# A change to a kernel

A Trainium2 kernel in raw Bass. Each change is traced through the code before it is run; then its result is given, and at the end why.

## The inputs

From the reference program:

~~~python
D_MODEL = 1024
BATCH = 1
SEQ = 512
DEPTH = 1
NSA_HEADS = 16
NSA_KV_GROUPS = 2
NSA_HEADS_PER_GROUP = NSA_HEADS // NSA_KV_GROUPS
NSA_HEAD_DIM = 64
CMP_BLOCK = 32
CMP_STRIDE = 16
CMP_HIDDEN = 256
SLC_BLOCK = 64
SLC_TOPN = 16
WINDOW = 512
Q_BLOCK = 128
ROPE_THETA = 500000.0
ROPE_DIM = NSA_HEAD_DIM // 4
FORCED_SCORE = 1.0e4
RET_HEADS = 8
RET_KEY_DIM = 64
RET_VAL_DIM = 128
RET_CHUNK = 128
RET_ROPE_THETA = 10000.0
D_FF = 2816
EPS = 1e-6
GN_EPS = 1e-5
NEG_INF = -1e30
NSA_Q_W = NSA_HEADS * NSA_HEAD_DIM
NSA_KV_W = NSA_KV_GROUPS * NSA_HEAD_DIM
NSA_GATE_W = 3 * NSA_HEADS
RET_QK_W = RET_HEADS * RET_KEY_DIM
RET_V_W = RET_HEADS * RET_VAL_DIM
IN_WIDTHS = (NSA_Q_W, NSA_KV_W, NSA_KV_W, NSA_KV_W, NSA_KV_W, NSA_KV_W, NSA_KV_W,
             NSA_GATE_W, RET_QK_W, RET_QK_W, RET_V_W, RET_V_W, 2 * D_MODEL)
D_IN = sum(IN_WIDTHS)
CHUNK = 64
D_MIX = D_MODEL
DIFF_HEADS = 4
DIFF_QK_DIM = 64
DIFF_V_DIM = 2 * DIFF_QK_DIM
DIFF_WIDTH = DIFF_HEADS * DIFF_V_DIM
def setup_inputs(seed=0):
    out = dict(first_inputs(seed))
    for name, value in second_inputs(seed + 1).items():
        if name != "x":
            out[name + "_2"] = value
    return out
def setup_inputs(seed=0):
    import zlib
    import numpy as np
    out = dict(_drawn_inputs(seed))
    spreads = {}
    factors = {'ffn1_norm': 5.458,
     'mix_norm': 4.074,
     'cmp_pos_emb': 3.727,
     'ret_gn_gain': 8.0,
     'ffn2_norm': 7.522,
     'final_norm': 2.933,
     'rel_bias_2': 3.162,
     'ada_b_2': 4.879,
     'norm_g_2': 3.673,
     'diff_q_norm_2': 8.0,
     'diff_k_norm_2': 8.0,
     'diff_lambda_2': 5.944,
     'diff_sub_norm_2': 4.576,
     'mla_q_a_norm_2': 8.0,
     'mla_kv_a_norm_2': 8.0,
     'w_uq_2': 3.551,
     'w_uk_2': 3.914,
     'mla_q_norm_2': 8.0,
     'mla_k_norm_2': 8.0}
    for name, (base, spread) in spreads.items():
        noise = np.random.default_rng([zlib.crc32(name.encode()), seed]).standard_normal(out[name].shape)
        drawn = base * np.exp(spread * noise) if base else spread * noise
        out[name] = __import__('jax').numpy.asarray(drawn.astype(out[name].dtype))
    for name, factor in factors.items():
        out[name] = (out[name] * factor).astype(out[name].dtype)
    return out
~~~

## The kernel

This version passes the check below. Parts that the changes do not touch are left out, as marked.

~~~python
from contextlib import ExitStack
import math
import numpy as np
import concourse.bass as bass
from concourse import mybir
F32 = mybir.dt.float32
F32R = mybir.dt.float32r
BF16 = mybir.dt.bfloat16
I32 = mybir.dt.int32
ALU = mybir.AluOpType
ACT = mybir.ActivationFunctionType
AX = mybir.AxisListType.X
P = 128
S = 512
D = 1024
KD = D // P
NT = S // P
# ... lines 18 to 23 left out
HEADS = 16
GROUPS = 2
DH = 64
NCMP = (S - 32) // 16 + 1
NCP = 32
NROW = 2 * NCP
RH = 8
SCALE = DH ** -0.5
# ... lines 32 to 52 left out
G_C, G_ADAB, G_MOD, G_EPS, G_GNEPS, G_MISC, G_RST = 64, 72, 96, 124, 125, 126, 132
# ... lines 54 to 56 left out
def constants():
# ... lines 58 to 85 left out
    for rep in range(4):
        for i, b in enumerate(STEP_BUCKET):
# ... lines 88 to 95 left out
    decay = np.where(d[None] >= 0, np.exp(np.maximum(d, 0)[None] * lg[:, None, None]), 0.0) * SCALE
    return c, decay.astype(np.float32)
def build(nc, A, out):
    ctx = ExitStack()
    with ctx:
        ctx.enter_context(nc.allow_non_contiguous_dma(reason="short vectors of one number a feature"))
        names = {}
        def sem(name):
            if name not in names:
                names[name] = ctx.enter_context(nc.semaphore(name))
            return names[name]
        base = [16512]
        def at(name, shape, dt, offset=None):
            size = int(np.prod(shape[1:])) * 4
            if offset is None:
                offset = base[0]
                base[0] += (size + 31) // 32 * 32
            assert offset + size <= 229344, (name, offset + size)
# ... lines 114 to 120 stand in the diff
        xg = at("xg", [P, KD, S], F32, base[0] - KD * S * 4)
        w_raw = [at(f"w_raw{i}", [P, 2048], F32) for i in range(2)]
        w_hi = [at(f"w_hi{i}", [P, 2048], F32R) for i in range(2)]
        w_lo = [at(f"w_lo{i}", [P, 2048], F32R) for i in range(2)]
# ... lines 125 to 142 left out
        swapped = [at(f"swapped{i}", [P, S], F32, ARENA + kb * KB) for i, kb in enumerate((94, 27, 90, 32))]
# ... lines 144 to 153 left out
        qT = at("qT", [P, KD, S], F32, N0)
        kv_c = at("kv_c", [P, 2, S], F32, N0 + 16 * KB)
        kv_s = at("kv_s", [P, 2, S], F32, N0 + 20 * KB)
        kz = at("kz", [P, 2, GROUPS, S], F32, N0 + 24 * KB)
        mask = at("mask", [P, S], F32, N0 + 32 * KB)
        vtok = at("vtok", [P, NT, 256], F32, N0 + 40 * KB)
        gates = at("gates", [P, NT, 48], F32, N0 + 44 * KB)
        T3 = at("T3", [P, 2, 16, NROW], F32, ARENA)
        w1 = at("w1", [P, 16, 256], F32, ARENA + 8 * KB + 256)
        w1v = [at(f"w1v{i}", [P, n, 256], F32, o) for i, (n, o) in enumerate(((8, ARENA + 84 * KB), (4, ARENA + 80 * KB), (4, N0 + 34 * KB)))]
# ... lines 164 to 177 left out
        Pm = [at(f"Pm{i}", [P, 2, S], F32, ARENA + (80 + 4 * i) * KB) for i in range(2)]
        PTm = [at(f"PTm{i}", [P, 2, S], F32, ARENA + (88 + 4 * i) * KB) for i in range(2)]
# ... lines 180 to 234 left out
        bias = at("bias", [P, NT, S], F32, ARENA + 40 * KB)
# ... lines 236 to 249 left out
        bank = [ctx.enter_context(nc.psum_tensor(f"bank{i}", [P, S], F32)) for i in range(8)]
# ... lines 251 to 317 left out
        q_hi = [part(f"q_hi{h}", kb) for h, kb in enumerate((24, 40, WH, WL))]
        k_hi = [part(f"k_hi{h}", kb) for h, kb in enumerate((26, 42, WH + 2, WL + 2))]
        q_rope = [part(f"q_rope{h}", kb) for h, kb in enumerate((28, 44, WH + 4, WL + 4))]
        kp_hi = [part(f"kp_hi{h}", kb) for h, kb in enumerate((30, 56, WH + 6, WL + 6))]
        KP_AT = (48, 50, 58, 94)
        kp = [part(f"kp{h}", kb, F32) for h, kb in enumerate(KP_AT)]
        kp_lo = [part(f"kp_lo{h}", kb) for h, kb in enumerate(KP_AT)]
# ... lines 325 to 327 left out
        for i, name in enumerate(names_in_order):
# ... lines 329 to 333 left out
        for s, (parts, kt, w) in enumerate(slabs):
# ... lines 335 to 358 left out
        pair_units = lambda hp, ts: [(hp, t, br) for t in ts for br in range(2)]
        second = pair_units(1, (3, 2, 1, 0))
        UNITS = pair_units(0, range(NT))
        UNITS += second[:2]
        for t in range(NT):
# ... lines 364 to 371 stand in the diff
        FULL_AT = {COMPRESSED: 0}
        for hp in range(1, 8):
            FULL_AT[max(u for u in range(U0) if UNITS[u][0] == hp)] = hp
        swap_buf = lambda r: swapped[r % 2 if r < 10 else r % 2 * 2 if r < 18 else 0 if r < 20 else 3]
        swap_of = lambda j: j if j < 10 else j - 1
        swap_used = {**{r: r - 1 for r in range(2, 10)}, **{r: r for r in range(12, 19)}, 19: 20}
        attended = lambda u: u + 1 - sum(1 for w in UNITS[:u + 1] if w[0] is None)
        @block.sync
        def _(sp):
            def load(dst, src, name):
                sp.dma_start(dst, src).then_inc(sem(name), 16)
# ... lines 383 to 388 left out
            for i in range(10):
                src = qT[:, i, :] if i < 8 else kv_s[:, i - 8, :]
# ... lines 391 to 396 left out
            def swap_halves(src, half, evacuated):
                r = count.get("swaps", 0)
                count["swaps"] = r + 1
                sp.wait_ge(acc_free, evacuated)
                if r in swap_used:
                    sp.wait_ge(sem("rope_done"), swap_used[r])
                for b in (0, 64):
                    for o in (0, half):
                        sp.dma_start(swap_buf(r)[b + o:b + o + half, :], src[b + half - o:b + 2 * half - o, :]).then_inc(sem(f"swap_landed{r % 2}"), 16)
            load(cst[:, 0:2 * P], A["consts"][:, 0:2 * P], "ident_landed")
            load_x(0)
            for s, (parts, kt, w) in enumerate(slabs):
# ... lines 409 to 419 left out
                if s >= 2:
                    sp.wait_ge(s_hi, s - 1)
                    sp.wait_ge(s_lo, s - 1)
                v = slab_view(w_raw[s % 2], s)
                for k0, k1, c0, c1, src in parts:
# ... lines 425 to 427 left out
                    sp.dma_start(dst, src).then_inc(s_raw[s % 2], 16)
                for tile in early.get(s - 3, []):
                    swap_halves(*tile)
                if 3 <= s < 19:
                    i = s - 3
                    if i >= 3:
                        sp.wait_ge(sem("ada_used"), i - 2)
                    load(ada_w[i % 3][:, :], wa[:, i // 2, 1536 * (i % 2):1536 * (i % 2) + 1536], f"ada_landed{i % 3}")
                if s == first_slab["qk"] + 1:
                    sp.wait_ge(acc_full, first_acc["qk"])
                    load(pos_tok[:, :], A["cmp_pos_emb"][0].rearrange("(c j) d -> c (j d)", j=2), "pos_tok_landed")
                    load(w1[:, :, :], A["cmp_k_w1"][0].rearrange("(c p) n -> p c n", p=P), "cmp_landed")
                    for i, n2 in enumerate(("cmp_k_w2", "cmp_v_w2")):
                        for dup in range(2):
                            load(w2[:, i, :, 64 * dup:64 * dup + 64], A[n2][0].rearrange("(c p) n -> p c n", p=P), "cmp_landed")
                if s == first_slab["qk"] + 3:
                    sp.wait_ge(sem("rs_ready"), 2)
# ... lines 445 to 448 left out
                        c0 += n
                if s == first_slab["zg"] + 1:
                    for i in range(2):
                        sp.wait_ge(sem(f"bias_stored{i}"), 128)
                    for h in range(4):
                        for t in range(NT):
                            if h:
                                sp.wait_ge(sem("nm_ready"), 80 + 4 * h - 3 + t)
                            else:
                                sp.wait_ge(sem("s_full"), U0 + 8)
                            load(bias[:, t, :], bias_dram[h, t * P:(t + 1) * P, :], f"bias_landed{t}")
                if s == first_slab["ffn1_up1"] + 3:
                    sp.wait_ge(sem("ada_used"), 16)
                    for i in range(2):
                        load(gate_b[32 * i:32 * i + 1, :], A["ada_b_2"][0:1, 2 * D + S * i:2 * D + S * i + S], "gate_b_landed")
                if s == first_slab["ffn1_down1"] + 4:
                    sp.wait_ge(sem("mod_rows_ready"), 3)
                    for j in range(6):
                        q = 32 * (j % 4)
                        load(mod_dram[j * S:(j + 1) * S].rearrange("(o n) -> o n", o=1), mod_rows[j // 4][q:q + 1, :], "mod_stored")
                if s == first_slab["ffn1_down1"] + 6:
# ... lines 470 to 476 stand in the diff
                        if pair < 2:
                            sp.wait_ge(sem("o_free"), 8)
                        else:
                            sp.wait_ge(sem("r_m"), 8 * (pair - 1))
                        for h in (2 * pair, 2 * pair + 1):
                            load(dec[h % 4], A["decay"][h], f"dec_landed{h % 4}")
                if s == first_slab["ffn2_up0"] + 2:
                    sp.wait_ge(acc_full, first_acc["ffn2_up0"])
# ... lines 485 to 487 left out
            for i in range(2 * NT):
                cols, t = slice(i // NT * 512, i // NT * 512 + 512), i % NT
                sp.wait_ge(sem("osb_ready"), i + 1)
                sp.dma_start(out[0, t * P:(t + 1) * P, cols], osb[:, t, cols]).then_inc(sem("out_stored"), 16)
            sp.wait_ge(sem("out_stored"), 32 * NT)
        @block.gpsimd
# ... lines 494 to 503 stand in the diff
            pool.wait_ge(sem("hidden_ready"), 1)
            for i in range(16):
                t = i % 4
                pool.wait_ge(sem(f"bias_landed{t}"), 16 * (i // 4 + 1))
                pool.tensor_add(bias[:, t, :], bias[:, t, :], hidden[t]).then_inc(sem("bias_ready"), 1)
        count = {}
        def tick(ins, name):
            ins.then_inc(sem(name), 1)
            count[name] = count.get(name, 0) + 1
            return count[name]
        UNITS2 = [(kind, h, t) for kind in (1, 0) for h in range(4) for t in range(NT)]
# ... lines 515 to 523 left out
        def _(act):
# ... lines 525 to 545 left out
            def square(n, k):
# ... lines 547 to 549 left out
                if n == 3:
                    if k > 1:
                        act.wait_ge(sem("sqg_added"), max(1, k - 2))
                    act.activation(sqg[k % 2][:, :], x[:, k, :], ACT.Square, scale=col[:, G_ROOT + k:G_ROOT + k + 1]).then_inc(sem("nsqg"), 1)
                act.activation((sq_w if n == 2 else sq)[k % 2][:, :], x[:, k, :], ACT.Square).then_inc(sem("nsq"), 1)
                if n == 3:
                    act.activation(xg[:, k, :], x[:, k, :], ACT.Copy, scale=col[:, G_OUT + k:G_OUT + k + 1]).then_inc(sem("xg_ready"), 1)
            def high(n, k):
                act.wait_ge(acc_free, first_acc[("xT", "ffn1_down1", "wout")[n]] + k + 1)
                g = (G_F1, G_MIX, G_F2)[n] + k
                act.activation(h_hi[:, k, :], x[:, k, :], ACT.Copy, scale=col[:, g:g + 1]).then_inc(sem("h_hi_ready"), 1)
# ... lines 561 to 570 left out
            def deviation(n):
# ... lines 572 to 574 left out
                act.activation((std, std, std_w, rsf)[n][:, :], bank[5][:, :], ACT.Sqrt, bias=col[:, G_EPS:G_EPS + 1], scale=1.0 / D).then_inc(sem("nstd"), 1)
            def big_norm(n):
# ... lines 577 to 581 left out
                else:
                    act.wait_ge(sem("gmm"), 1)
                    act.activation(std[:, :], bank[4][:, :], ACT.Sqrt, bias=col[:, G_EPS2:G_EPS2 + 1], scale=1.0 / D).then_inc(sem("token_std"), 1)
# ... lines 585 to 591 left out
            def norm_square(src):
# ... lines 593 to 595 left out
                tick(act.activation(nsq[q % 4][:, :], src, ACT.Square), "ssq")
            def norm_sqrt(sums, batch, parts, scale):
# ... lines 598 to 600 left out
                ins = act.activation(std[parts, :], bank[5][parts, :], ACT.Sqrt, bias=col[parts, G_EPS:G_EPS + 1], scale=scale)
                tick(ins, "sstd")
# ... lines 603 to 610 left out
            for k in range(4, KD):
                act.wait_ge(sem("x_full"), k - 3)
                act.activation(h_hi[:, k, :], bank[k][:, :], ACT.Copy, scale=col[:, G_F1 + k:G_F1 + k + 1]).then_inc(sem("h_hi_ready"), 1)
# ... lines 614 to 616 left out
            for t in range(NT):
                act.activation(xsq[:, :], xin[:, t, :], ACT.Square, accum_out=xstat[:, 0, t:t + 1]).then_inc(sem("x_sums"), 1)
                act.wait_ge(sem("x_sums"), t + 1)
            act.activation(xstat[:, 1, :], xstat[:, 0, :], ACT.Sqrt, bias=col[:, G_EPS:G_EPS + 1], scale=1.0 / D).then_inc(sem("nstd"), 1)
            act.wait_ge(sem("cols_ready"), 2)
            act.activation(sc_f[:, :], col[:, G_C:G_C + KD], ACT.Silu).then_inc(sem("c_silu"), 1)
            def ffn(f, n):
                def gate(i, a):
                    if f == "ffn2" and a < first_acc["ffn2_down0"]:
                        prepare(i)
                    if i % 2 == 0:
                        m = count.get("act_gate", 0)
                        act.wait_ge(acc_free, a + 1)
                        tick(act.activation(silu[m % 2][:, :], silu[m % 2][:, :], ACT.Silu), "act_gate")
# ... lines 631 to 644 left out
            def signs(i):
# ... lines 646 to 648 left out
                act.activation(step_of(i)[:, :], posb, ACT.Sign, bias=tsig[:, b:b + 1]).then_inc(sem("sign_ready"), 1)
            def prepare(i):
                if i == 7:
                    act.wait_ge(sem("lam_sum"), 1)
                    act.activation(lamt[:, 2:4], bank[7][:, 0:2], ACT.Exp).then_inc(sem("lam_exp"), 1)
# ... lines 654 to 663 left out
            def vg(i, a):
                act.wait_ge(sem("rst_ready"), 1)
                act.wait_ge(acc_full, a + 1)
                act.activation(gates[:, i, :], bank[a % 4][:, 256:304], ACT.Sigmoid, scale=col[:, G_RST + i:G_RST + i + 1]).then_inc(sem("gates_ready"), 1)
            each_slab("vg", vg, 2)
            def exps(u, b, n, maps, scale):
                act.wait_ge(sem("nm_ready"), attended(u))
                if u >= 2:
                    act.wait_ge(sem("pt_full"), u - 1)
# ... lines 673 to 681 stand in the diff
                if u >= 2:
                    act.wait_ge(sem("pv_done"), attended(u - 2))
                for i in range(maps):
                    last = act.activation(PTm[u % 2][:, i, 0:n], bank[4 + i][:, 0:n], ACT.Copy)
                last.then_inc(sem("pt_evac"), 1)
# ... lines 687 to 693 stand in the diff
                act.activation(seen, seen, ACT.Exp, scale=SCALE).then_inc(sem("p_exp"), 1)
# ... lines 695 to 701 stand in the diff
            exps1(0)
            for u in range(U0):
                if u + 1 < U0:
                    exps1(u + 1)
                evac1(u)
                if u == 2:
                    act.wait_ge(sem("gelu_in"), 1)
                    act.activation(gl[1][:, :], gl[0][:, :], ACT.Tanh, scale=0.7978845608028654).then_inc(sem("gelu_tanh"), 1)
# ... lines 710 to 716 left out
            def value_rows(i, a):
# ... lines 718 to 722 left out
                for e in range(2):
                    ins = act.activation(rv[:, t, s * 256 + e * P:s * 256 + e * P + P], bank[a % 4][:, e * P:e * P + P], ACT.Copy,
                                         scale=col[:, G_RST + t:G_RST + t + 1], accum_out=rsum[:, t, e:e + 1])
# ... lines 726 to 729 left out
            def rg(i, a):
# ... lines 731 to 735 left out
                if i == 1:
                    act.wait_ge(sem("r_sums"), 1)
                    act.activation(rstd[:, :], bank[4][:, :], ACT.Sqrt, bias=col[:, G_GNEPS:G_GNEPS + 1], scale=1.0 / P).then_inc(sem("r_std"), 1)
# ... lines 739 to 751 left out
            def bias_out(t):
# ... lines 753 to 755 left out
                act.activation(bout[t % 2][:, :], bank[6 + t % 2][:, :], ACT.Copy, scale=1.0 / SCALE).then_inc(sem("bias_out"), 1)
# ... lines 757 to 820 left out
                act.activation(q_rope[h][own, :], qm[own, 4 + h // 2, :], ACT.Copy).then_inc(sem("head_hi"), 1)
                act.activation(kp_hi[h], kp[h], ACT.Copy).then_inc(sem("head_hi"), 1)
            def diff_values(i, a):
                if i == 0:
# ... lines 825 to 831 stand in the diff
                act.activation(dv[:, t, s * 256:(s + 1) * 256], bank[a % 4][:, 0:256], ACT.Copy, scale=col[:, G_RST + t:G_RST + t + 1]).then_inc(acc_free, 1)
                if i == 4:
                    for b in range(2):
                        act.wait_ge(sem(f"bias_stored{b}"), 128)
# ... lines 836 to 838 left out
            each_slab("cq", latent, 2, 1)
            each_slab("dqa", latent_squares, 2)
            each_slab("uq", key_squares, 6)
            each_slab("dkb", query_squares, 2)
# ... lines 843 to 849 stand in the diff
                p1 = Pm[u % 2][:, 1, :]
                act.wait_ge(sem("sum_ready"), attended(u))
                act.activation(p1, p1, ACT.Copy, scale=mstat[:, u % 2, 7:8]).then_inc(sem("map1_ready"), 1)
            for v in range(len(UNITS2)):
# ... lines 854 to 860 stand in the diff
                    high_parts(2 + v // 2)
                if v >= 5 and v % 4 == 1:
                    head_out(v // 4 - 1)
            head_out(7)
# ... lines 865 to 879 left out
        def _(pe):
# ... lines 881 to 894 left out
            def mm3(o, l, r, first, last):
                pe.matmul(o, l[0], r[0], start=first, stop=False)
                pe.matmul(o, l[0], r[1], start=False, stop=False)
                return pe.matmul(o, l[1], r[0], start=False, stop=last)
# ... lines 899 to 910 left out
            def first_tiles(wh, wl, places, src, ready, between=None):
# ... lines 912 to 915 left out
                for k in range(KD):
# ... lines 917 to 919 left out
                    for i, (k0, cols) in enumerate(places):
# ... lines 921 to 940 left out
            def norm_sum(weights, quarter, start, stop, again=False):
# ... lines 942 to 945 left out
                if not again:
                    tick(ins, "smm")
            def widen(batch, quarter, row, n=1):
# ... lines 949 to 955 left out
                if n == 1:
                    c = 32 * (quarter % 2) + row
                    tick(pe.matmul(wide_bank(j)[:, :], pick[:, c:c + 1].to_broadcast([P, P]), rs_rows[quarter // 2][:, :], start=True, stop=True), "wide_full")
# ... lines 959 to 962 left out
                tick(ins, "wide_full")
# ... lines 964 to 1074 left out
            def compress(c, first=False, last=False):
                for i in range(2):
                    w = w1[:, c, :] if i == 0 else w1v[0][:, c, :] if c < 8 else w1v[c // 4 - 1][:, c % 4, :]
                    ins = pe.matmul(bank[7][64 * i:64 * i + NROW, 0:256], T3[:, i, c, :], w, start=first, stop=last)
# ... lines 1079 to 1093 left out
            def scores(u):
                hp, t, br = UNITS[u]
                if u >= 2:
                    pe.wait_ge(sem("p_exp"), u - 1)
                if hp is None:
                    pe.wait_ge(sem("rope_done"), 11)
                    for m in range(8):
                        ins = pe.matmul(bank[2 * (u % 2)][:, 2 * m * NCP:2 * (m + 1) * NCP], qT[:, m, t * P:(t + 1) * P],
                                        kcz[:, :, m // 4, :], start=True, stop=True)
# ... lines 1103 to 1112 stand in the diff
                if u:
                    pe.wait_ge(sem("pt_evac"), u)
                for i in range(maps):
                    if i:
                        pe.wait_ge(sem("p1_ready"), attended(u))
                    for b in range(blocks):
                        ins = pe.transpose(bank[4 + i][:, b * P:(b + 1) * P], Pm[u % 2][:, i, b * P:(b + 1) * P], ident)
                ins.then_inc(sem("pt_full"), 1)
# ... lines 1121 to 1127 stand in the diff
                for j in range(4):
                    ins = pe.transpose(bank[4][:, j * P:(j + 1) * P], sc[t % 2][:, 4 * j:4 * j + 4, :], ident)
                ins.then_inc(sem("pt_full"), 1)
            def values(u):
                hp, t, br = UNITS[u]
# ... lines 1133 to 1145 stand in the diff
                    if hp == 0:
                        pe.wait_ge(sem("pt_evac"), u + 1)
                    for t in range(NT):
                        for e in range(2):
                            h = 2 * hp + e
                            ins = pe.matmul(place(e, t), vcz[:, h % 4, hp // 4, :], pTc[:, t, h // 4, :], start=False, stop=t == NT - 1)
# ... lines 1152 to 1161 left out
            for u in range(U0):
                if u + 2 < U0:
# ... lines 1164 to 1167 left out
                if u < 2:
                    for c in (12 + 2 * u, 13 + 2 * u):
                        ins = compress(c, last=c == 15)
# ... lines 1171 to 1179 left out
            values(U0 - 1)
# ... lines 1181 to 1244 left out
            for m in range(KD):
                for i, src in enumerate(((a_hi, a_lo), (r_hi, r_lo))):
# ... lines 1247 to 1360 left out
            def scores2(v):
                kind, h, t = UNITS2[v]
                u, q = U0 + v, slice(UNITS2[v][2] * P, UNITS2[v][2] * P + P)
# ... lines 1364 to 1382 left out
            def values2(v):
# ... lines 1384 to 1391 left out
                ins.then_inc(sem("pv_done"), 1)
# ... lines 1393 to 1410 left out
            pe.wait_ge(sem("pt_evac"), U0 + len(UNITS2))
# ... lines 1412 to 1453 left out
        def _(dve):
            def done(ins, name="dve_seq"):
                dve.wait_ge(sem(name), tick(ins, name))
# ... lines 1457 to 1492 left out
            def add_square(n, k):
                s_, t_ = (sq_w, sqsum_w) if n == 2 else (sq, sqsum)
# ... lines 1495 to 1591 left out
            def modulate(i):
# ... lines 1593 to 1596 left out
                if i >= 2:
                    dve.wait_ge(sem("ada_used"), i - 1)
                    tick(dve.scalar_tensor_tensor(half, ada_w[i % 3][:, :], sc_f[:, i // 2:i // 2 + 1], half, ALU.mult, ALU.add), "ada_used")
                else:
                    tick(dve.tensor_scalar(half, ada_w[i % 3][:, :], sc_f[:, 0:1], None, ALU.mult), "ada_used")
            def prepare(m):
# ... lines 1603 to 1610 left out
                if m == 1:
# ... lines 1612 to 1615 left out
                    done(dve.tensor_scalar(lim, lim, 64.0, None, ALU.add))
                if m == 2:
                    a0, a1, a2, a3 = (z[:, :] for z in ang)
                    done(dve.tensor_scalar(a0, posb, cst[:, C_MISC + 1:C_MISC + 2], None, ALU.mult))
                    done(dve.tensor_scalar(a1, a0, 1.0 / (2 * math.pi), None, ALU.mult))
                    done(dve.tensor_scalar(a1, a1, 12582912.0, None, ALU.add))
                    done(dve.tensor_scalar(a1, a1, 12582912.0, None, ALU.subtract))
                    for part in TURN:
                        done(dve.scalar_tensor_tensor(a0, a1, -part, a0, ALU.mult, ALU.add))
                    done(dve.tensor_scalar(a1, a0, math.pi / 2, None, ALU.add))
                    done(dve.tensor_scalar(a2, a1, math.pi, -2 * math.pi, ALU.is_gt, ALU.mult))
# ... lines 1627 to 1630 left out
                if m == 3:
                    for q in range(4):
                        r = slice(32 * q, 32 * q + 32)
                        done(dve.tensor_scalar(thr[r, :], posb[r, q:S:4], cst[r, C_MISC:C_MISC + 1], None, ALU.add))
                if m == 4:
                    dve.wait_ge(sem("dcol_full"), 1)
                    done(dve.tensor_copy(dcol[:, :], bank[4][:, 0:4]))
                    done(dve.tensor_scalar(dsig[:, :], bank[4][:, 0:4], 0.5, None, ALU.mult))
                    for q in range(4):
                        r = slice(32 * q, 32 * q + 1)
                        done(dve.scalar_tensor_tensor(dsig[r, :], bank[4][r, 4:8], 0.5, dsig[r, :], ALU.mult, ALU.add))
                    done(dve.memset(wf[:, :], 0.0))
                    done(dve.memset(wsig[:, :], 0.0))
                    done(dve.tensor_scalar(tsig[:, :], thr[:, :], -1.0, 0.5, ALU.mult, ALU.add))
# ... lines 1645 to 1648 left out
                    for i, w in enumerate((wf, wsig)):
# ... lines 1650 to 1654 left out
                if m == 6:
                    done(dve.tensor_mul(col[:, G_ROOT:G_ROOT + KD], col[:, G_FIN:G_FIN + KD], col[:, G_FIN:G_FIN + KD]))
                    done(dve.tensor_scalar(col[:, G_ROOT:G_ROOT + KD], col[:, G_ROOT:G_ROOT + KD], EPS, None, ALU.add), "root_in")
                    done(dve.tensor_mul(col[:, G_OUT:G_OUT + KD], col[:, G_FIN:G_FIN + KD], col[:, G_MOD + 8:G_MOD + 16]), "gain_out")
                    done(dve.memset(col[:, G_EPS2:G_EPS2 + 1], EPS * EPS), "gain_out")
                if m == 5:
# ... lines 1661 to 1663 left out
                    done(dve.tensor_scalar(col[:, G_SUB:G_SUB + 1], col[:, G_SUB:G_SUB + 1], 1.0 - LAM_INIT, None, ALU.mult))
            step_at = [8]
            def steps(i):
# ... lines 1667 to 1669 left out
                tick(dve.tensor_scalar(step_of(i)[:, :], posb, thr[:, b:b + 1], None, ALU.is_ge), "step_ready")
# ... lines 1671 to 1675 left out
            def ffn(f, n):
                for half in range(2):
# ... lines 1678 to 1692 left out
                    if f == "ffn1" and half:
                        dve.wait_ge(sem("ada_full"), 1)
                        dve.wait_ge(sem("gate_b_landed"), 32)
                        tick(dve.tensor_copy(mod_rows[0][:, :], bank[7][:, :]), "mod_rows_ready")
                        for q in (0, 32):
                            tick(dve.tensor_add(mod_rows[1][q:q + 1, :], bank[6][q:q + 1, :], gate_b[q:q + 1, :]), "mod_rows_ready")
                    for m in range(KD):
                        free(dve.scalar_tensor_tensor(x[:, m, :], take()[:, :], 0.5, x[:, m, :], ALU.mult, ALU.add))
# ... lines 1701 to 1717 left out
            def rope_key(i):
                rope(kv_s[:, i, :], cosN, sinN,
                     [(kz[64 * e:64 * e + 64, i, g, :], (64 * g, 64 * g + 64)) for g in range(GROUPS) for e in range(2)])
            for j in range(12):
                scale_tile((qT[:, j, :] if j < 8 else (kv_c, kv_s)[(j - 8) // 2][:, j % 2, :]))
# ... lines 1723 to 1728 left out
                if j == 5:
                    dve.wait_ge(sem("mod_full"), 1)
                    done(dve.tensor_add(col[:, G_MOD:G_MOD + 16], bank[7][:, 32:48], col[:, G_ADAB:G_ADAB + 16]))
                    done(dve.scalar_tensor_tensor(col[:, G_MOD + 8:G_MOD + 16], col[:, G_MOD + 8:G_MOD + 16], 1.0, col[:, G_N2:G_N2 + 8], ALU.add, ALU.mult), "mod_ready")
                if 1 <= j <= 8:
                    rope(qT[:, j - 1, :], cosN, sinN, [(qT[:, j - 1, :], (0, P))])
# ... lines 1735 to 1739 left out
                if j >= 8 and j < 10:
                    i = j - 8
                    for g in range(GROUPS):
                        for odd in range(2):
                            q = slice(64 * g, 64 * g + 64)
                            tokens = kv_c[q, i, :].rearrange("p (n c two) -> p two c n", c=8, two=2)[:, odd, :, :]
                            for late in range(2):
                                blocks = T3[64 * odd:64 * odd + 64, i, 8 * late:8 * late + 8, NCP * g:NCP * g + NCMP]
                                place = posT[q, odd, 8 * late:8 * late + 8].unsqueeze(2).to_broadcast([64, 8, NCMP])
                                tick(dve.tensor_add(blocks, tokens[:, :, late:late + NCMP], place), "T3_ready")
                    if i:
                        tick(dve.memset(T3[:, :, :, NCMP:NROW:NCP], 0.0), "T3_ready")
# ... lines 1752 to 1754 left out
            for t in range(NT):
                dve.wait_ge(sem("gates_ready"), t + 1)
                scale_rows(vtok[:, t, :], t, 256)
# ... lines 1758 to 1761 left out
            done(dve.memset(mask[:, 0:S - P], 0.0))
            done(dve.tensor_copy(mask[:, S - P:S], cst[:, C_CAUS:C_CAUS + P]))
            def gelu_in():
# ... lines 1765 to 1767 left out
                done(dve.tensor_scalar(gl[0][:, :], gl[0][:, :], 0.044715, 1.0, ALU.mult, ALU.add))
                done(dve.tensor_mul(gl[0][:, :], gl[0][:, :], hid[:, :]), "gelu_in")
            def gelu_out():
                dve.wait_ge(sem("gelu_tanh"), 1)
                done(dve.scalar_tensor_tensor(hid[:, :], gl[1][:, :], 1.0, hid[:, :], ALU.add, ALU.mult), "hid_cmp_ready")
            def hidden_rows():
                dve.wait_ge(sem("hidT_full"), 1)
                for i in range(2):
                    turned = bank[7][:, 256:512].rearrange("p (c i g n) -> p c i g n", c=2, i=2, g=2)[:, :, i, :, 0:NCMP]
                    done(dve.tensor_scalar(hidT[:, :, i, :, 0:NCMP], turned, 0.5, None, ALU.mult), "dve_seq" if i else "hidT_ready")
# ... lines 1778 to 1796 left out
            def cmp_peaks(u, t):
                n = 8 * t + 8
                s_ = sc[t % 2][:, :, 0:n]
                add = cst[:, C_CADD + t * NCP:C_CADD + t * NCP + n].unsqueeze(1).to_broadcast([P, HEADS, n])
                dve.wait_ge(sem("s_full"), u + 1)
                if t >= 2:
                    dve.wait_ge(sem("pt_full"), UNITS.index((None, t - 2, None)) + 1)
                done(dve.tensor_add(s_, bank[2 * (u % 2)][:, :].rearrange("p (h n) -> p h n", h=HEADS)[:, :, 0:n], add))
                done(dve.reduce_max(sstat[:, 0, :], s_, AX))
                done(dve.tensor_sub(s_, s_, sstat[:, 0, :].unsqueeze(2).to_broadcast([P, HEADS, n])), "cmp_in")
            def cmp_weigh(u, t):
                n = 8 * t + 8
                s_ = sc[t % 2][:, :, 0:n]
                dve.wait_ge(sem("p_exp"), u + 1)
                if t == 0:
                    done(dve.tensor_mul(s_, s_, cst[:, C_CM01:C_CM01 + n].unsqueeze(1).to_broadcast([P, HEADS, n])))
                done(dve.reduce_sum(sstat[:, 1, :], s_, AX))
                if t == 0:
                    done(dve.tensor_scalar(sstat[:, 1, :], sstat[:, 1, :], 1e-20, None, ALU.max))
# ... lines 1816 to 1824 stand in the diff
                if hp is None:
                    if front is not None:
                        sums(front, 2)
                    cmp_peaks(u, t)
# ... lines 1829 to 1841 stand in the diff
            def pair_low(hp):
# ... lines 1843 to 1852 stand in the diff
            for u in range(U0):
                if UNITS[u][0] is None:
                    cmp_weigh(u, UNITS[u][1])
                else:
                    if u == U0 - 1:
# ... lines 1858 to 1876 left out
                if u + 2 < U0:
# ... lines 1878 to 1901 left out
            def centre(i):
# ... lines 1903 to 1906 left out
                tick(dve.scalar_tensor_tensor(v, rsum[:, t, :].unsqueeze(2).to_broadcast([P, 2, P]), -1.0 / P, v, ALU.mult, ALU.add), "rv_ready")
            def decays(i):
# ... lines 1909 to 1913 left out
                for e in range(2):
# ... lines 1915 to 1917 left out
                    tick(dve.tensor_mul(rS[2 * (i % 2) + e][:, 0:n], bank[4 + e][:, 0:n], dec[d][:, 0:n]), "r_m")
# ... lines 1919 to 1926 left out
            def spread_scale(half):
                dve.wait_ge(sem("r_wide"), half + 1)
                for q in range(4):
                    h = 4 * half + q
                    dve.wait_ge(sem("r_o"), h + 1)
                    done(dve.scalar_tensor_tensor(ro[:, h, :], ro[:, h, :], col[:, G_GN + h:G_GN + h + 1], bank[4 + q][:, :], ALU.mult, ALU.mult), "r_scaled")
# ... lines 1933 to 1937 left out
            for m in range(KD):
# ... lines 1939 to 1941 left out
                if m == 1:
                    dve.wait_ge(sem("r_std"), 1)
                    done(dve.reciprocal(rinv[:, :], rstd[:, :]), "r_inv")
# ... lines 1945 to 1982 left out
            def spread(what, i):
                if what == "k":
                    j = count.get("wide_used", 0)
                    dve.wait_ge(sem("wide_full"), j + 1)
                    done(dve.scalar_tensor_tensor(kp[i], ckr[:, 1, :], col[:, G_KP:G_KP + 1], wide_bank(j)[:, :], ALU.mult, ALU.mult))
# ... lines 1988 to 1992 left out
            def low_part(h, i):
# ... lines 1994 to 2003 left out
                tick(ins, "head_split")
            def evacuate(dst, t=None):
# ... lines 2006 to 2017 left out
                if slot == 3:
                    dve.wait_ge(sem("nstd"), 4)
                    done(dve.reciprocal(rsf[:, :], rsf[:, :]))
# ... lines 2021 to 2038 left out
                if slot == 27:
                    dve.wait_ge(sem("sign_ready"), 64)
                    for t in range(NT):
                        done(dve.tensor_scalar(hidden[t], posb, lim[:, t:t + 1], NEG, ALU.is_ge, ALU.mult), "hidden_ready" if t == 3 else "dve_seq")
# ... lines 2043 to 2072 left out
            def peaks2(v):
                kind, h, t = UNITS2[v]
# ... lines 2075 to 2077 left out
                add = hidden[t] if kind else bias[:, t, :]
# ... lines 2079 to 2089 left out
                tick(dve.tensor_scalar(mstat[:, u % 2, 7:8], mstat[:, u % 2, 7:8], neglam, None, ALU.mult), "sum_ready")
            def weigh2(v):
# ... lines 2092 to 2096 left out
                    tick(dve.scalar_tensor_tensor(p0, p0, mstat[:, u % 2, 6:7], Pm[u % 2][:, 1, :], ALU.mult, ALU.add), "p_ready")
                    return
                sums(u, 1)
                dve.wait_ge(sem("sum_ready"), attended(u))
                tick(dve.tensor_scalar(p0, p0, mstat[:, u % 2, 6:7], None, ALU.mult), "p_ready")
# ... lines 2102 to 2163 left out
~~~

## The check

Each version is built for the chip and then run in the instruction-level simulator with its race detector on. The run must end, and the outputs must be finite and agree with the reference within bounds. A version can fail by a data race, a semaphore race, a deadlock, NaN or inf, wrong values, a read of memory that it has not written, or a refusal by the build. The simulator fills memory that was never written with NaN and refuses most reads of bytes that still belong to an earlier tile.

## Change 1, to the kernel above

~~~diff
--- before.py
+++ after.py
@@ -114,7 +114,7 @@
             return nc.alloc_sbuf_tensor_at(name, shape, dt, offset=offset)
         cst = at("cst", [P, C_END], F32)
         col = at("col", [P, G_END], F32)
-        mstat = at("mstat", [P, 2, 8], F32)
+        mstat = at("mstat", [P, 2, 16], F32)
         x = at("x", [P, KD, S], F32)
         h_hi = at("h_hi", [P, KD, S], F32R)
         h_lo = at("h_lo", [P, KD, S], F32R)
@@ -364,8 +364,12 @@
             UNITS += [second[2 + t], (None, t, None)]
         COMPRESSED = len(UNITS) - 1
         UNITS += second[6:]
+        BOTH = 2
         for hp in range(2, 8):
-            UNITS += pair_units(hp, range(NT))
+            UNITS += [(hp, t, BOTH) for t in range(2)] + pair_units(hp, range(2, NT))
+        branches = lambda br: (0, 1) if br == BOTH else (br,)
+        widths = lambda u: len(branches(UNITS[u][2])) * (UNITS[u][1] + 1) * P
+        span = lambda t, i: slice(i * (t + 1) * P, (i + 1) * (t + 1) * P)
         U0 = len(UNITS)
         score_bank = lambda u: bank[2 * (u % 2):2 * (u % 2) + 2] if u < U0 else bank[2 - 2 * (u % 2):4 - 2 * (u % 2)]
         FIRST = [min(u for u in range(U0) if UNITS[u][0] == hp) for hp in range(8)]
@@ -470,7 +474,7 @@
                     sp.wait_ge(sem("mod_stored"), 16 * 6)
                     load(mod_turn[:, :], mod_dram[0:2 * D].rearrange("(k p) -> k p", p=P), "mod_landed")
                 if s == first_slab["zg"] + 2:
-                    sp.wait_ge(sem("nm_ready"), 84)
+                    sp.wait_ge(sem("nm_ready"), attended(U0 + 19))
                     load(gate_row[:, :], mod_dram[2 * D:3 * D].rearrange("(o n) -> o n", o=1).broadcast_to([P, D]), "gate_landed")
                 for pair, at_slab in enumerate((first_slab["rv"], first_slab["rv"], first_slab["rg"], first_slab["rg"] + 1)):
                     if s == at_slab:
@@ -494,10 +498,11 @@
         def _(pool):
             def weigh(u):
                 hp, t, br = UNITS[u]
-                n, g0 = (t + 1) * P, 6 * hp + 1 + br
                 pool.wait_ge(sem("sum_ready"), attended(u))
-                p_ = Pm[u % 2][:, 0, 0:n]
-                pool.tensor_scalar(p_, p_, mstat[:, u % 2, 6:7], gates[:, t, g0:g0 + 1], ALU.mult, ALU.mult).then_inc(sem("p_ready"), 1)
+                for i, b in enumerate(branches(br)):
+                    p_, g0 = Pm[u % 2][:, 0, span(t, i)], 6 * hp + 1 + b
+                    ins = pool.tensor_scalar(p_, p_, mstat[:, u % 2, 8 * i + 6:8 * i + 7], gates[:, t, g0:g0 + 1], ALU.mult, ALU.mult)
+                ins.then_inc(sem("p_ready"), 1)
             for u in range(U0):
                 if UNITS[u][0] is not None:
                     weigh(u)
@@ -673,9 +678,11 @@
                 else:
                     act.wait_ge(sem("w1v_used"), u + 1)
                 for i in range(maps):
-                    last = act.activation(Pm[u % 2][:, i, 0:n], score_bank(u)[i][:, 0:n], ACT.Exp,
-                                          bias=mstat[:, u % 2, 2 + i:3 + i], scale=scale,
-                                          accum_out=mstat[:, u % 2, 4 + i:5 + i])
+                    for j in range(b):
+                        c, m = slice(j * n, j * n + n), 8 * j + i
+                        last = act.activation(Pm[u % 2][:, i, c], score_bank(u)[i][:, c], ACT.Exp,
+                                              bias=mstat[:, u % 2, 2 + m:3 + m], scale=scale,
+                                              accum_out=mstat[:, u % 2, 4 + m:5 + m])
                 last.then_inc(sem("p_exp"), 1)
             def evac(u, n, maps):
                 act.wait_ge(sem("pt_full"), u + 1)
@@ -687,7 +694,7 @@
             def exps1(u):
                 hp, t, br = UNITS[u]
                 if hp is not None:
-                    exps(u, 0, (t + 1) * P, 2, -1.0)
+                    exps(u, len(branches(br)), (t + 1) * P, 2, -1.0)
                     return
                 seen = sc[t % 2][:, :, 0:8 * t + 8]
                 act.wait_ge(sem("cmp_in"), t + 1)
@@ -695,7 +702,7 @@
             def evac1(u):
                 hp, t, br = UNITS[u]
                 if hp is not None:
-                    evac(u, (t + 1) * P, 2)
+                    evac(u, widths(u), 2)
                     return
                 act.wait_ge(sem("pt_full"), u + 1)
                 act.activation(pTc[:, t, :, :].rearrange("p j q -> p (j q)"), bank[4][:, :], ACT.Copy).then_inc(sem("pt_evac"), 1)
@@ -825,7 +832,7 @@
                     norm_sqrt(22, 1, slice(0, P), col[:, G_ADAB:G_ADAB + 1])
                     act.wait_ge(sem("rst_ready"), 2)
                 if i == 7:
-                    exps(U0, 0, S, 1, -1.0)
+                    exps(U0, 1, S, 1, -1.0)
                 act.wait_ge(acc_full, a + 1)
                 act.wait_ge(acc_free, a)
                 s, t = i // 4, i % 4
@@ -843,7 +850,7 @@
             each_slab("ukv", rest_squares, 8)
             each_slab("dv", diff_values, 4)
             def head_out(i):
-                act.wait_ge(sem("pv_done"), 64 + 4 * i + 4)
+                act.wait_ge(sem("pv_done"), attended(U0 - 1) + 4 * i + 4)
                 act.activation((latent_out + diff_out)[i], bank[6 + i % 2][:, :], ACT.Copy).then_inc(sem("o_free"), 1)
             def weigh_second_map(v):
                 u = U0 + v
@@ -854,7 +861,7 @@
                 if UNITS2[v][0] == 0:
                     weigh_second_map(v)
                 if v + 1 < len(UNITS2):
-                    exps(U0 + 1 + v, 0, S, 2 - UNITS2[v + 1][0], -1.0)
+                    exps(U0 + 1 + v, 1, S, 2 - UNITS2[v + 1][0], -1.0)
                 evac(U0 + v, S, 1)
                 if v in (0, 2):
                     act.wait_ge(acc_full, first_acc["zg"])
@@ -1103,10 +1110,11 @@
                     ins.then_inc(sem("s_full"), 1)
                     return
                 n, g = (t + 1) * P, hp // 4
-                for e in range(2):
-                    r = slice(64 * e, 64 * e + 64)
-                    ins = pe.matmul(bank[2 * (u % 2) + e][:, 0:n], qT[r, hp, t * P:(t + 1) * P], kz[r, br, g, 0:n],
-                                    start=True, stop=True)
+                for i, b in enumerate(branches(br)):
+                    for e in range(2):
+                        r = slice(64 * e, 64 * e + 64)
+                        ins = pe.matmul(bank[2 * (u % 2) + e][:, span(t, i)], qT[r, hp, t * P:(t + 1) * P], kz[r, b, g, 0:n],
+                                        start=True, stop=True)
                 ins.then_inc(sem("s_full"), 1)
             def turn(u, blocks, maps):
                 pe.wait_ge(sem("p_ready"), attended(u))
@@ -1121,7 +1129,7 @@
             def turn1(u):
                 hp, t, br = UNITS[u]
                 if hp is not None:
-                    turn(u, t + 1, 2)
+                    turn(u, widths(u) // P, 2)
                     return
                 pe.wait_ge(sem("cmp_p"), t + 1)
                 pe.wait_ge(sem("pt_evac"), u)
@@ -1133,13 +1141,15 @@
                 place = lambda e, t: bank[6 + hp % 2][64 * e:64 * e + 64, t * P:(t + 1) * P]
                 if hp is not None:
                     pe.wait_ge(sem("pt_evac"), u + 1)
-                    if u >= 2 and (t, br) == (0, 0):
+                    if u >= 2 and t == 0 and br in (0, BOTH):
                         pe.wait_ge(sem("o_free"), hp - 1)
-                    c = 128 * br + 64 * (hp // 4)
-                    for b in range(t + 1):
-                        for e in range(2):
-                            ins = pe.matmul(place(e, t), vtok[:, b, c:c + 64], PTm[u % 2][:, e, b * P:(b + 1) * P],
-                                            start=u in FIRST and b == 0, stop=False)
+                    for i, branch in enumerate(branches(br)):
+                        c = 128 * branch + 64 * (hp // 4)
+                        for b in range(t + 1):
+                            k = i * (t + 1) + b
+                            for e in range(2):
+                                ins = pe.matmul(place(e, t), vtok[:, b, c:c + 64], PTm[u % 2][:, e, k * P:(k + 1) * P],
+                                                start=u in FIRST and k == 0, stop=False)
                     ins.then_inc(sem("pv_done"), 1)
                 if u in FULL_AT:
                     hp = FULL_AT[u]
@@ -1816,9 +1826,9 @@
                 done(dve.reciprocal(sstat[:, 2, :], sstat[:, 1, :]))
                 done(dve.tensor_mul(sstat[:, 2, :], sstat[:, 2, :], gates[:, t, 0:48:3]))
                 done(dve.tensor_mul(s_, s_, sstat[:, 2, :].unsqueeze(2).to_broadcast([P, HEADS, n])), "cmp_p")
-            def neg_scores(u, i, n, add, scale):
-                s_ = score_bank(u)[i][:, 0:n]
-                return dve.tensor_tensor_reduce(s_, s_, add, -scale, 3.0e38, ALU.add, ALU.min, mstat[:, u % 2, 2 + i:3 + i])
+            def neg_scores(u, i, n, add, scale, j=0):
+                s_, m = score_bank(u)[i][:, j * n:j * n + n], 8 * j + 2 + i
+                return dve.tensor_tensor_reduce(s_, s_, add, -scale, 3.0e38, ALU.add, ALU.min, mstat[:, u % 2, m:m + 1])
             def peaks(u):
                 hp, t, br = UNITS[u]
                 front = u - 1 if u and u != 4 and UNITS[u - 1][0] is not None else None
@@ -1829,13 +1839,19 @@
                     return
                 n = (t + 1) * P
                 dve.wait_ge(sem("s_full"), u + 1)
-                neg_scores(u, 0, n, mask[:, S - n:S], SCALE)
+                js = range(len(branches(br)))
+                for j in js:
+                    neg_scores(u, 0, n, mask[:, S - n:S], SCALE, j)
                 if front is not None:
                     sums(front, 2)
-                tick(neg_scores(u, 1, n, mask[:, S - n:S], SCALE), "nm_ready")
+                for j in js:
+                    ins = neg_scores(u, 1, n, mask[:, S - n:S], SCALE, j)
+                tick(ins, "nm_ready")
             def sums(u, maps):
                 dve.wait_ge(sem("p_exp"), u + 1)
-                tick(dve.reciprocal(mstat[:, u % 2, 6:6 + maps], mstat[:, u % 2, 4:4 + maps]), "sum_ready")
+                both = 2 if u < U0 and UNITS[u][2] == BOTH else 1
+                stat = mstat[:, u % 2, :].rearrange("p (j c) -> p j c", j=2)[:, 0:both, :]
+                tick(dve.reciprocal(stat[:, :, 6:6 + maps], stat[:, :, 4:4 + maps]), "sum_ready")
             def pair_high(hp):
                 dve.wait_ge(sem("pair_full"), hp + 1)
                 done(dve.tensor_copy(a_hi[:, hp, :], bank[6 + hp % 2][:, :]))
@@ -1843,10 +1859,11 @@
                 done(dve.tensor_sub(a_lo[:, hp, :], bank[6 + hp % 2][:, :], a_hi[:, hp, :]), "o_free")
             def weigh_second(u):
                 hp, t, br = UNITS[u]
-                g1 = 6 * hp + 4 + br
-                p_ = Pm[u % 2][:, 1, 0:(t + 1) * P]
                 dve.wait_ge(sem("sum_ready"), attended(u))
-                tick(dve.tensor_scalar(p_, p_, mstat[:, u % 2, 7:8], gates[:, t, g1:g1 + 1], ALU.mult, ALU.mult), "p1_ready")
+                for i, b in enumerate(branches(br)):
+                    p_, g1 = Pm[u % 2][:, 1, span(t, i)], 6 * hp + 4 + b
+                    ins = dve.tensor_scalar(p_, p_, mstat[:, u % 2, 8 * i + 7:8 * i + 8], gates[:, t, g1:g1 + 1], ALU.mult, ALU.mult)
+                tick(ins, "p1_ready")
             dve.wait_ge(sem("gates_ready"), 4)
             peaks(0)
             peaks(1)
~~~

### Trace

1. Hunks in order.
- `mstat` grows from [P,2,8] to [P,2,16].
- `UNITS`: for hp 2..7, t 0 and 1 merge both branches under `BOTH`; helpers `branches`, `widths`, `span`; `U0` changes.
- Sync, slab zg+2: the `nm_ready` 84 becomes `attended(U0 + 19)`.
- Pool `weigh`: one op per branch, columns 8i+6 of `mstat`, one `p_ready`.
- Scalar `exps`: inner loop over `b` parts, `accum_out` at 8j+4+i.
- `exps1`, `evac1`: part count and width.
- `exps(U0,...)`, `exps(U0+1+v,...)`: b is 1.
- `head_out`: the `pv_done` 64 becomes `attended(U0 - 1)`.
- Tensor `scores`, `turn1`, `values`: two spans per unit, `start` on k == 0.
- Vector `neg_scores`, `peaks`, `sums`, `weigh_second`: second part j, columns 8j.

2. Unit count. Before: `pair_units(0, range(NT))` gives 8, `second[:2]` gives 2, the four-trip loop gives 8, `second[6:]` gives 2, and six pairs of 8 give 48, so U0 = 68. Four units are compressed, so `attended(67)` = 64. This agrees with the old 64 in `head_out`, and 84 agrees with `attended(87)` = 88 - 4. After: each of the six pairs has 2 + 4 = 6 units, so U0 = 20 + 36 = 56 and `attended(55)` = 52. Both are even, so the parity used by `score_bank` and `mstat[:, u % 2]` at the border to the second phase is kept.

3. Widths. For `BOTH` with t = 0, n = 128: `span(0,0)` is 0..128 and `span(0,1)` 128..256. With t = 1, n = 256: 0..256 and 256..512, which is 512 fp32 = 2 KiB, exactly one bank. `Pm` and `PTm` rows are S = 512 wide. `turn` gets widths/128 = 2 or 4 blocks, up to column 512. No access leaves its tile or bank.

4. Statistics columns. For j = 0: peaks 2,3, sums 4,5, reciprocals 6,7. For j = 1: peaks 10,11, sums 12,13, reciprocals 14,15. `sums` views 16 columns as (2, 8) and takes `0:both`, so a `BOTH` unit inverts 4,5 and 12,13 into 6,7 and 14,15. `weigh` reads 6 and 14, `weigh_second` 7 and 15. Every column has a writer first: `neg_scores`, then `exps` after `nm_ready`, then `sums` after `p_exp`. For second-phase units `both` is 1 because `u < U0` fails, which matches b = 1.

5. Does `b` in `exps` have an old meaning? The old calls passed 0, and no printed line of the body used it before the new loop. With b = 0 the new loop would leave `last` unset, but every caller now passes 1 or 2: `exps1` passes `len(branches(br))`, the others 1.

6. Accumulation in `values`. At hp = 2, t = 0, `u in FIRST` holds and k runs 0, 1: only k = 0 has `start=True`, for e = 0 and e = 1. These are partitions 0..63 and 64..127, different quadrants, so neither clears the other's bits; the Trainium skill's PSUM page makes the cleared zone one bank by the quadrants written. At k = 1 the columns of t = 0 accumulate. At t = 1 the bits are clear, so the first matmul overwrites. Token block b pairs with transposed block i(t+1)+b: for t = 1, i = 1, b = 0, k = 2, columns 256..384, which `span(1,1)` filled with branch 1. The gate columns 6hp+1+b and 6hp+4+b agree with the branch. The values are right.

7. Signals per unit. `s_full`, `nm_ready`, `p_exp`, `sum_ready`, `p_ready`, `p1_ready`, `pt_full`, `pt_evac` and `pv_done` still increase once per attended or listed unit, each on the last instruction of its engine's loop. The `o_free` condition, `t == 0 and br in (0, BOTH)`, fires once a pair as before. Waits written through `u` and `attended(u)` move together.

8. Which waits with absolute numbers remain? Two fewer candidates need care after `84` and `64` were rewritten. Sync at zg+1, outside every hunk, has `sp.wait_ge(sem("nm_ready"), 80 + 4 * h - 3 + t)` for h = 1..3. In the old count, 64 + 16 = 80 marks the end of the kind-1 units, and 80 + 4(h-1) + t + 1 is the peak of unit (0, h-1, t), the last reader of the old `bias` rows. So 80 stood for `attended(U0 - 1) + 16`, which is now 52 + 16 = 68. The line was not moved.

9. What total does `nm_ready` reach now? First-phase `peaks` ticks it once for each of 52 units. The rewritten wait at `attended(U0 + 19)` uses one tick per second-phase unit, as did the old 84; there are 2·4·4 = 32 entries in `UNITS2`. The total is 52 + 32 = 84; before it was 96, which covered the old last wait of 80 + 12 - 3 + 3 = 92. Now h = 2, t = 0 waits for 80 + 8 - 3 + 0 = 85, and h = 3, t = 3 for 92. 85 > 84, so the sync queue cannot pass it.

10. Does it stick even earlier? h = 1, t = 0 waits for 81 = 52 + 29, the peak of v = 28, which is kind 0, h = 3, t = 0. That unit uses `bias[:, t, :]` in `peaks2`, whose wait lines are left out, and pool adds `hidden` only after `bias_landed` reaches 16·(i//4 + 1), i.e. after the h = 3 load that sync has not issued. If `peaks2` waits for `bias_ready` the stop comes at h = 1; either way 85 is out of reach. Behind it on sync stand the later slab loads, the `out` stores and the last `out_stored` wait, and pool waits for `bias_landed` as well.

11. Could an earlier fault pre-empt this? `mstat` adds 64 bytes per partition; the allocation total cannot be formed from the printed lines. The tensor operands are float32 in legal memories; the pool ops read SBUF only. Before second-phase zg nothing unordered appears in the changed lines: the second `neg_scores` part is on the same vector queue as the first, and `exps` waits for the tick on the last.

12. Weighing: the first-phase arithmetic holds up, but an unrewritten absolute count of `nm_ready` asks for more increments than the shortened unit list produces. This is certain on every schedule. The forecast is a hang in the sync engine's bias loading, with the other engines waiting behind it.

Verdict before the run: it deadlocks (chance of passing: 3 in 100).

### Result

The version deadlocked.

~~~text
DeadlockException: Deadlock detected!
simulate(): machine quiescent with 18 timeline(s) still parked — deadlock:
  core 0 I-1135: parked on SemWait { wait: SyncWait { sync_type: semaphore, id: 136, ant_name: Some("bias_landed0"), wait_mode: sem_ge_imm, wait_value: Some(32), wait_reg: None }, receive_overhead_ns: 35 }
  core 0 I-11743: parked on SemWait { wait: SyncWait { sync_type: semaphore, id: 145, ant_name: Some("p_ready"), wait_mode: sem_ge_imm, wait_value: Some(72), wait_reg: None }, receive_overhead_ns: 12 }
  core 0 I-15401: parked on SemWait { wait: SyncWait { sync_type: semaphore, id: 147, ant_name: Some("bias_ready"), wait_mode: sem_ge_imm, wait_value: Some(5), wait_reg: None }, receive_overhead_ns: 11 }
  core 0 I-2868: parked on SemWait { wait: SyncWait { sync_type: semaphore, id: 144, ant_name: Some("sum_ready"), wait_mode: sem_ge_imm, wait_value: Some(72), wait_reg: None }, receive_overhead_ns: 8 }
[cut]
~~~

## Why change 1 failed

Another version passed the same check. Against the failing version:

~~~diff
--- before.py
+++ after.py
@@ -457,7 +457,7 @@
                     for h in range(4):
                         for t in range(NT):
                             if h:
-                                sp.wait_ge(sem("nm_ready"), 80 + 4 * h - 3 + t)
+                                sp.wait_ge(sem("nm_ready"), attended(U0 - 1) + 13 + 4 * h + t)
                             else:
                                 sp.wait_ge(sem("s_full"), U0 + 8)
                             load(bias[:, t, :], bias_dram[h, t * P:(t + 1) * P, :], f"bias_landed{t}")
~~~

The sync queue gates each reload of `bias` with `sp.wait_ge(sem("nm_ready"), 80 + 4 * h - 3 + t)`. Change 1 lets `BOTH` units do two branches with one `nm_ready` tick, so U0 falls from 68 to 56 and `attended(U0 - 1)` from 64 to 52, but this line keeps 80.

In the old kernel 81 (h = 1, t = 0) was the peak of second-phase unit 16, the first unit whose peak reads `bias`: 64 + 17. Now that peak is tick 69, and 81 is the peak of unit 28, which itself needs a later reload.

The message shows the cycle. Pool stands at `bias_landed0` 32, the h = 1, t = 0 reload. A wait for `bias_ready` 5, likely the vector queue at unit 20, needs pool's fifth add. The `sum_ready` and `p_ready` waits for 72 belong to unit 19 (52 + 20). So `nm_ready` stays near 72 and sync never sees 81; sync's own line is not in the printed part.

The repair, `attended(U0 - 1) + 13 + 4 * h + t`, gives 69 and follows the unit list. It cures the fault. A chip would hang too: the deciding rule, from the code, is that a wait whose value needs the load behind it cannot pass, and the Trainium skill's hang page names unsatisfiable semaphore waits as a cause.

The trace in hindsight. The forecast was right. Step 8 decided it, by finding the constant 80 left behind and giving its true value, 68 = 52 + 16. Step 9's totals recount: 84 ticks in all, against waits of 85 to 92 for h = 2 and h = 3. Step 10 holds as well: 81 = 52 + 29 is unit 28, h = 3, t = 0.



Step 10 left open where the stop comes, since the waits of `peaks2` are left out. The result settles it: a wait for `bias_ready` 5 and one for `bias_landed0` 32 are parked, so the stop is at h = 1, t = 0, before 85 is asked for. That the values of the first phase are right was not shown by this run.

To carry over. When a change merges work units so that a semaphore is ticked fewer times, search every wait on that semaphore, on all queues and outside the diff, for literal totals. Recompute which unit each one now names and whether that unit can run before the wait passes.
